# A change to a kernel

A Trainium2 kernel in Tile for eight cores. Each change is traced through the code before it is run; then its result is given, and at the end why.

## The inputs

From the reference program:

~~~python
D_MODEL = 2048
BATCH = 1
SEQ = 512
DEPTH = 1
S5_WIDTH = D_MODEL // 4
S5_GROUP = 16
S5_GROUPS = S5_WIDTH // S5_GROUP
S5_STATE = 64
S5_DT_MIN = 1e-3
S5_DT_MAX = 1e-1
POOL_WIDTH = D_MODEL // 4
POOL_WINDOWS = (2, 4, 8, 16)
POOL_NGROUPS = len(POOL_WINDOWS)
POOL_GROUP = POOL_WIDTH // POOL_NGROUPS
GLA_HEADS = 4
GLA_V_WIDTH = D_MODEL // 2
GLA_K_WIDTH = GLA_V_WIDTH // 2
GLA_DK = GLA_K_WIDTH // GLA_HEADS
GLA_DV = GLA_V_WIDTH // GLA_HEADS
GLA_GATE_RANK = 16
GLA_TAU = 16.0
GLA_CHUNK = 64
MIX_WIDTH = S5_WIDTH + POOL_WIDTH + GLA_V_WIDTH
IN_SPLITS = (S5_WIDTH, POOL_WIDTH, GLA_K_WIDTH, GLA_K_WIDTH, GLA_V_WIDTH, GLA_GATE_RANK, GLA_V_WIDTH)
IN_WIDTH = sum(IN_SPLITS)
D_FF = 5632
CONV_WIDTH = 3
PLE_DIM = 256
EPS = 1e-6
kernel_name = "hymba_s5_pool_gla_hybrid"
~~~

The reference program's inputs, by name, type and shape, before any split over the cores:

~~~text
x: bfloat16 [1, 512, 2048]
p: bfloat16 [1, 1, 512, 256]
norm_mix_w: bfloat16 [1, 2048]
w_in: bfloat16 [1, 2048, 4112]
s5_a_re: bfloat16 [1, 32, 64]
s5_a_im: bfloat16 [1, 32, 64]
s5_log_dt: bfloat16 [1, 32]
s5_b_re: bfloat16 [1, 32, 64, 16]
s5_b_im: bfloat16 [1, 32, 64, 16]
s5_c_re: bfloat16 [1, 32, 16, 64]
s5_c_im: bfloat16 [1, 32, 16, 64]
s5_d: bfloat16 [1, 512]
s5_w_glu: bfloat16 [1, 512, 512]
s5_b_glu: bfloat16 [1, 512]
pool_w: bfloat16 [1, 4, 128, 128]
pool_scale: bfloat16 [1, 512]
gla_w_a2: bfloat16 [1, 16, 512]
gla_b_a: bfloat16 [1, 512]
gla_norm_w: bfloat16 [1, 256]
w_out: bfloat16 [1, 2048, 2048]
norm_ffn_w: bfloat16 [1, 2048]
w_up: bfloat16 [1, 2048, 11264]
conv_w: bfloat16 [1, 3, 5632]
conv_b: bfloat16 [1, 5632]
w_down: bfloat16 [1, 5632, 2048]
norm_ple_w: bfloat16 [1, 2048]
w_ple: bfloat16 [1, 256, 2048]
w_pg: bfloat16 [1, 2048, 2048]
final_norm_w: bfloat16 [2048]
~~~

## The kernel

This version passes the check below. Parts that the changes do not touch are left out, as marked.

~~~python
import math
import ml_dtypes
import numpy as np
import concourse.bass as bass
from concourse import mybir
ALL = ("core_a", "core_b", "hbm")
HEAD = ("core_a", "core_b")
GROUPS = [list(range(8))]
BF = mybir.dt.bfloat16
F32 = mybir.dt.float32
I32 = mybir.dt.int32
U16 = mybir.dt.uint16
AF = mybir.ActivationFunctionType
ALU = mybir.AluOpType
AX = mybir.AxisListType
EPS = 1e-6
D = 2048
FF = 704
def input_shard_spec():
    return {
        "s5_a_re": (None, ALL, None),
        "s5_a_im": (None, ALL, None),
# ... lines 23 to 43 left out
def _bf(a):
    return np.ascontiguousarray(a, dtype=np.float32).astype(ml_dtypes.bfloat16)
def _constants():
# ... lines 47 to 69 left out
    c["cf"] = np.concatenate([np.tile(mult, (128, 1)), sg, -0.5 * one, math.pi / 2 * one], axis=1)
# ... lines 71 to 80 left out
NM = 81
def kernel(tc, ins, outs):
    nc = tc.nc
    V, A, P, T = nc.vector, nc.scalar, nc.gpsimd, nc.tensor
# ... lines 85 to 92 left out
    S = nc.sync
    LE, TS = "natural_log_exp_and_others", "silu_and_others"
# ... lines 95 to 98 left out
    ):
        def acc(name, shape=(128, 512), dt=F32):
            return pp.tile(list(shape), dt, name=name, tag="acc", bufs=5)
        def mix(name, shape=(128, 512), dt=F32):
            return pp.tile(list(shape), dt, name=name, tag="mix", bufs=3)
        def tmp(name, shape, dt=F32, bufs=1, tag=None):
            return sp.tile(list(shape), dt, name=name, tag=tag or name, bufs=bufs)
        def mm(out, lhsT, rhs, start, stop, **kw):
            return T.matmul(out, lhsT, rhs, start=start, stop=stop, **kw)
        class Exchange:
            def __init__(self, outs):
                self.cm = tc.collective(replica_groups=GROUPS, shared_outs=outs, sems=len(outs))
                self.cc = self.cm.__enter__()
                self.sems = list(self.cc.sems)
            def send(self, out, in_):
                recv = self.sems.pop(0)
                inc = self.cc.remote_dma_broadcast_einops(out, in_, remote_sem=recv, repeat="R p f -> S p R f")
                self.cc.wait_inc(recv, inc, acquire=[out])
                if not self.sems:
                    self.cm.__exit__(None, None, None)
                    current.pop()
        current = []
        def exchange(outs):
            current.append(Exchange(outs))
        def allgather(out, in_):
            if not current:
                exchange([out])
            current[-1].send(out, in_)
        ENG = mybir.EngineType
        with tc.manual_schedule(engines={ENG.PE, ENG.DVE, ENG.Activation, ENG.SP, ENG.Pool}):
            vra = wp.tile([64, 128], BF, name="vra")
            vrb = wp.tile([64, 128], BF, name="vrb")
# ... lines 131 to 133 left out
            xtt = [wp.tile([128, 2, D], BF, name=f"xt{h}", tag=f"M{h}") for h in range(2)]
            xt = [xtt[i // 2][:, i % 2, :] for i in range(4)]
            win = wp.tile([128, 16, 656], BF, name="win", tag="R1")
            wsrc = ins["w_in"][0].rearrange("(k p) n -> p k n", p=128)
            head = pid // 2
            def load_win(dst, off, n, pieces):
                st = 16 // pieces
                for i in range(pieces):
                    ks = slice(st * i, st * i + st)
                    s_ = wsrc[:, ks, bass.ds(off, n)] if not isinstance(off, int) else wsrc[:, ks, off:off + n]
                    S.dma_start(out=win[:, ks, dst:dst + n], in_=s_)
# ... lines 145 to 147 left out
            vrc = wp.tile([4, 128], BF, name="vrc")
            V.memset(vrc[:], 0.0)
            wa2 = wp.tile([16, 128], BF, name="wa2")
            ce = wp.tile([64, 960], BF, name="ce")
            cr = tmp("crep", [64, 512], BF, tag="mmsg", bufs=2)
            cst = wp.tile([128, 896], BF, name="cst")
# ... lines 154 to 173 left out
            def row(r, n, src):
                S.dma_start(out=vrb[r:r + n, 0:src.shape[-1]], in_=src)
            row(35, 4, ins["pool_scale"][0].rearrange("(k p) -> k p", p=128))
            row(39, 2, ins["norm_ffn_w"][0].rearrange("(k p) -> k p", p=128))
            row(41, 2, ins["norm_ple_w"][0].rearrange("(k p) -> k p", p=128))
# ... lines 179 to 182 left out
            ca = wp.tile([128, 256], BF, name="ca")
            cf = wp.tile([128, 84], F32, name="cf")
# ... lines 185 to 190 left out
            ldt = wp.tile([128, 4], BF, name="ldt")
            X0 = wp.tile([128, 4, 16], BF, name="X0")
            Y0 = wp.tile([128, 4, 16], BF, name="Y0")
            craw = wp.tile([64, 2, 128], BF, name="craw")
# ... lines 195 to 207 left out
            poolc = wp.tile([128, 20], F32, name="poolc")
            P.dma_start(out=poolc[:], in_=dram_pool[bass.ds(pidp, 1), :, :].rearrange("o p f -> (o p) f"))
            wglu = wp.tile([64, 8, 64], BF, name="wglu")
# ... lines 211 to 213 left out
            def wload(out, in_):
                ins = S.dma_start(out=out, in_=in_).ins
                if len(queue) >= depth[0]:
                    tc.add_manual_dep(ins, queue[-depth[0]].name, mybir.DependencyInfo(mybir.DependencyClass.Sync, mybir.DependencyReason.DATA), reason="load depth")
                queue.append(ins)
            plw = wp.tile([128, 4, 128], BF, name="plw")
            wload(out=plw[:], in_=ins["pool_w"][0].rearrange("g c d -> c g d"))
            wo = wp.tile([128, 8, 2, 256], BF, name="wo", tag="WO")
            wosrc = ins["w_out"][0]
            wopool = wp.tile([128, 4, 256], BF, name="wopool", tag="wopool")
# ... lines 224 to 227 left out
            xcol = wp.tile([128, 4, 256], BF, name="xcol")
            wload(out=xcol[:], in_=xin[:, bass.ds(pid * 256, 256)].rearrange("(t p) c -> p t c", p=128))
            fnw = wp.tile([128, 256], BF, name="fnw")
            wload(out=fnw[:], in_=ins["final_norm_w"][:].partition_broadcast(128))
            wup = wp.tile([128, 22528], BF, name="wup")
# ... lines 233 to 248 left out
            ptok = wp.tile([128, 4, 256], BF, name="ptok", tag="ptok")
            wload(out=ptok[:], in_=ins["p"][0, 0].rearrange("(t p) c -> p t c", p=128))
            wple = wp.tile([128, 2, 256], BF, name="wple")
            wload(out=wple[:], in_=ins["w_ple"][0].rearrange("(k p) c -> p k c", p=128))
            def run(*gens):
                live = list(gens)
                while live:
                    for g in list(live):
                        if next(g, "end") == "end":
                            live.remove(g)
            def rsqrt_pool(out, ss, n, inv):
                v = tmp("rq_v", [128, 8], bufs=2)
                V.tensor_scalar(v[:, 0:n], ss, inv, EPS, ALU.mult, ALU.add)
                with tc.high_priority():
                    P.tensor_tensor(out, v[:, 0:n], neghalf.to_broadcast([128, n]), ALU.pow)
            def rsqrt_steps(out, ss, n, inv):
                v = tmp("rn_v", [128, 8])
                V.tensor_scalar(v[:, 0:n], ss, inv, EPS, ALU.mult, ALU.add)
                yield
                i = tmp("rn_i", [128, 8], I32)
                V.tensor_scalar(i[:, 0:n], v[:, 0:n].bitcast(I32), 1, -1, ALU.arith_shift_right, ALU.bitwise_xor)
                yield
                V.tensor_scalar_add_int(i[:, 0:n], i[:, 0:n], 0x5F3759E0)
                yield
                y = i[:, 0:n].bitcast(F32)
                for it in range(2):
                    a = tmp("rn_a", [128, 8], bufs=2)
                    V.scalar_tensor_tensor(a[:, 0:n], y, -0.5, y, ALU.mult, ALU.mult)
                    yield
                    V.tensor_tensor(a[:, 0:n], a[:, 0:n], v[:, 0:n], ALU.mult)
                    yield
                    if it < 1:
                        y2 = tmp("rn_y", [128, 8], bufs=2)
                        o = y2[:, 0:n]
                    else:
                        o = out
                    V.scalar_tensor_tensor(o, a[:, 0:n], 1.5, y, ALU.add, ALU.mult)
                    yield
                    y = o
            def rsqrt_dve(out, ss, n, inv):
                run(rsqrt_steps(out, ss, n, inv))
            ones_f = wp.tile([128, 128], F32, name="ones_f")
            V.memset(ones_f[:], 1.0)
            ones_b = wp.tile([128, 1], BF, name="ones_b")
            V.memset(ones_b[:], 1.0)
            resett = wp.tile([128, 256], F32, name="resett")
# ... lines 295 to 297 left out
            identft = wp.tile([128, 128], F32, name="identft")
            V.tensor_copy(identft[:], ident)
            identf = identft[:]
            def bcast_mm(name, rs):
                ps = mix(name + "_ps")
                for t in range(2):
                    dg = tmp("bc_dg", [128, 128], bufs=2)
                    V.tensor_scalar(dg[:], identf, rs[:, t:t + 1], None, ALU.mult)
                    mm(ps[:, 128 * t:128 * t + 128], ones_f[:], dg[:], True, True)
                return ps
            def bcast_ev(name, ps):
                out = tmp(name, [128, 256], tag={"rshb1": "g_m"}.get(name))
                (V.tensor_copy if name == "rsxb0" else A.copy)(out[:], ps[:, 0:256])
                return out
            def bcast_tokens(name, rs):
                return bcast_ev(name, bcast_mm(name, rs))
            xTT = wp.tile([128, 20, 512], BF, name="xTT", tag="WD")
            xT = [xTT[:, 0:16, 256 * h:256 * h + 256] for h in range(2)]
            xsq = xTT[:, 16:20, :].rearrange("p a b -> p (a b)")
            rsx = [wp.tile([128, 2], F32, name=f"rsx{h}") for h in range(2)]
            ssx = [wp.tile([128, 2], F32, name=f"ssx{h}") for h in range(2)]
            rsxb = {}
            xtp = {}
            def head_of(g, n):
                for _ in range(n):
                    next(g, None)
                    yield
            def square(h, t):
                junk, src = (xsq, xt[t]) if h == 0 else (xT[1][:, 8:16, :], xt[2 + t].rearrange("p (a b) -> p a b", a=8))
                A.activation(junk, src, AF.Square, accum_out=ssx[h][:, t:t + 1])
            def xtrans(h, kgs, ts_):
                for kg in kgs:
                    if (h, kg) not in xtp:
                        xtp[h, kg] = acc(f"xtp{h}_{kg}", [128, 4, 256], BF)
                    for k in range(4):
                        kk = 4 * kg + k
                        for t in ts_:
                            T.transpose(xtp[h, kg][:, k, 128 * t:128 * t + 128], xt[2 * h + t][:, 128 * kk:128 * kk + 128], ident)
            def xevac_v(h, kg, c):
                n = c.stop - c.start
                V.tensor_tensor(xT[h][:, 4 * kg:4 * kg + 4, c], xtp[h, kg][:, :, c], vA[:, 4 * kg:4 * kg + 4].unsqueeze(2).to_broadcast([128, 4, n]), ALU.mult)
            def xevac_p(h, kg):
                P.tensor_tensor(xT[h][:, 4 * kg:4 * kg + 4, :], xtp[h, kg][:], vA[:, 4 * kg:4 * kg + 4].unsqueeze(2).to_broadcast([128, 4, 256]), ALU.mult)
            def xevac_a(h, kg, ks=range(4)):
                for k in ks:
                    A.activation(xT[h][:, 4 * kg + k, :], xtp[h, kg][:, k, :], AF.Copy, scale=vA[:, 4 * kg + k:4 * kg + k + 1])
            vA = wp.tile([128, 64], F32, name="vA")
            vB = wp.tile([128, 64], F32, name="vB")
            vC = wp.tile([128, 4], F32, name="vC")
            S1 = wp.tile([128, 4, 16], BF, name="S1")
            S2 = wp.tile([128, 4, 16], BF, name="S2")
            r8 = wp.tile([128, 4], F32, name="r8")
            sn = wp.tile([128, 4, NM], F32, name="sn")
            cs = wp.tile([128, 4, NM], F32, name="cs")
            gext = wp.tile([128, 4, 15, 16], BF, name="gext")
            gm2 = wp.tile([128, 4, 8, 16], BF, name="gm2")
            q1 = wp.tile([128, 4, 8, 16], BF, name="q1")
            q2 = wp.tile([128, 4, 8, 16], BF, name="q2")
            hT = wp.tile([128, 2, 4, 128], BF, name="hT")
            dvb = wp.tile([64, 1], BF, name="dvb")
            dv = wp.tile([128, 4], F32, name="dv")
            tz = wp.tile([128, 4, 128], BF, name="tz")
            dvid = tmp("dvid", [128, 4, 128], tag="ygg")
            out_t = wp.tile([128, 4, 4, 8, 16], F32, name="outt", tag="M2")
# ... lines 362 to 371 left out
            def bc(ap, n):
                return ap.unsqueeze(2).to_broadcast([128, 4, n])
            def red(dst, src, k):
                V.tensor_scalar(k, src, 1.0 / (2 * math.pi), 12582912.0, ALU.mult, ALU.add)
                V.tensor_scalar(k, k, 12582912.0, None, ALU.subtract)
                V.scalar_tensor_tensor(dst, k, -6.28125, src, ALU.mult, ALU.add)
                V.scalar_tensor_tensor(dst, k, -(2 * math.pi - 6.28125), dst, ALU.mult, ALU.add)
                V.tensor_scalar(dst, dst, 3.1415925, -3.1415925, ALU.min, ALU.max)
            def outer(e, dst, a, pa, b, pb, op):
                sh = [128, 4, 8, 16]
                o = 0 if e is V else 2
                u1, u2 = out_t[:, o], out_t[:, o + 1]
                e.tensor_tensor(u1, a.unsqueeze(2).to_broadcast(sh), pa.unsqueeze(3).to_broadcast(sh), ALU.mult)
                e.tensor_tensor(u2, b.unsqueeze(2).to_broadcast(sh), pb.unsqueeze(3).to_broadcast(sh), ALU.mult)
                e.tensor_tensor(dst, u1, u2, op)
            def late_vec():
                vbps = mix("vbps", [128, 64], BF)
                T.transpose(vbps[:], vrb[:], ident[0:64, 0:64])
                V.tensor_copy(vB[:], vbps[:])
            def rsxb_make(h):
                rsxb[h] = bcast_tokens(f"rsxb{h}", rsx[h])
            cmt = tmp("cmats", [128, 8, 4])
            A1, A2p, A2n = cmt[:, 0, :], cmt[:, 1, :], cmt[:, 2, :]
            NN = cmt[:, 3:5, :]
            P1, P2 = tmp("cP1", [128, 2, 4]), tmp("cP2", [128, 2, 4])
            FF2 = tmp("cF", [128, 2, 4])
            ZZ = tmp("cZ", [128, 2, 4, 16])
            ZS = tmp("cZS", [128, 2, 4, 16])
            XY = tmp("cXY", [128, 2, 4, 16])
# ... lines 401 to 417 left out
            def tables_em():
                e2, em = sm["e2"], sm["em"]
                V.tensor_scalar(e2, em, -1.0, 1.0, ALU.mult, ALU.add)
                V.reciprocal(e2, e2)
                V.scalar_tensor_tensor(em, em, 2.0, e2, ALU.mult, ALU.mult)
                V.tensor_scalar(sm["r1"], em, 1.0, None, ALU.add)
# ... lines 424 to 440 left out
            def tables_r8():
                P.tensor_tensor(r8[:], sm["r1"], sm["r1"], ALU.mult)
                P.tensor_tensor(r8[:], r8[:], r8[:], ALU.mult)
                P.tensor_tensor(r8[:], r8[:], r8[:], ALU.mult)
            def hT_part(i, eng):
                src = (gext, gm2)[i]
                ps = mix(f"gtp{i}", [128, 4, 128], BF)
                for g in range(4):
                    T.transpose(ps[:, g, :], src[:, g, 0:8, :].rearrange("p s c -> p (s c)"), ident)
                (A.copy if eng is A else V.tensor_copy)(hT[:, i, :, :], ps[:])
            def tz_part():
                tps = mix("tps", [128, 4, 128])
                for g in range(4):
                    for t in range(8):
                        mm(tps[:, g, 16 * t:16 * t + 16], gext[:, g, 7 - t:15 - t, :].rearrange("p s c -> p (s c)"), S1[:, g, :], True, True)
                V.tensor_tensor(tz[:], dvid[:], tps[:], ALU.add)
            Sstt = wp.tile([128, 2, 128], F32, name="Sst")
            vst = wp.tile([128, 4, 64], F32, name="vst")
            xc = wp.tile([128, 4, 65], BF, name="xc")
            xs = wp.tile([128, 4, 65], BF, name="xs")
            zp = wp.tile([128, 16 + 512], F32, name="zp")
# ... lines 462 to 465 left out
            hbg = wp.tile([64, 1], F32, name="hbg")
            mg = [wp.tile([128, 8, 516], U16, name=f"mg{h}", tag=f"M{h}") for h in range(2)]
            hg = [wp.tile([128, 2, 8, 258], U16, name=f"hg{h}", tag=("M2", "M0")[h]) for h in range(2)]
            NB = dict(skip_group_check=True)
            pz = {}
            def sp_part(h, k0, k1):
                if k0 == 0:
                    pz["sp", h] = acc(f"psp{h}", [128, 256])
                for k in range(k0, k1):
                    mm(pz["sp", h][:], win[:, k, 384:512], xT[h][:, k, :], k == 0, k == 15)
            def kq_part(h, i, k0=0, k1=16):
                if i == 1 and k0 == 0:
                    pz["kq", h] = acc(f"pkq{h}", [128, 2, 256])
                for k in range(k0, k1):
                    mm(pz["kq", h][:, i, :], win[:, k, 128 * i:128 * i + 128], xT[h][:, k, :], k == 0, k == 15)
            def win_part(h, nm, k0=0, k1=16):
                if nm == "sp":
                    ps = acc(f"psp{h}", [128, 256])
                    for k in range(16):
                        mm(ps[:], win[:, k, 384:512], xT[h][:, k, :], k == 0, k == 15)
                elif nm == "vg":
                    ps = acc(f"pvg{h}", [128, 2, 144]) if k0 == 0 else pz["vg", h]
                    for k in range(k0, k1):
                        for t in range(2):
                            mm(ps[:, t, :], xT[h][:, k, 128 * t:128 * t + 128], win[:, k, 512:656], k == 0 and t == 0, k == 15, **NB)
                elif nm == "kq":
                    ps = acc(f"pkq{h}", [128, 2, 256])
                    for i in (1, 0):
                        for k in range(16):
                            mm(ps[:, i, :], win[:, k, 128 * i:128 * i + 128], xT[h][:, k, :], k == 0, k == 15)
                else:
                    ps = acc(f"pr{h}", [128, 256]) if k0 == 0 else pz["r", h]
                    for k in range(k0, k1):
                        mm(ps[:], win[:, k, 256:384], xT[h][:, k, :], k == 0, k == 15)
                pz[nm, h] = ps
            zt = {}
            ygs = [None, xTT[0:64, 16:20, :].rearrange("p a b -> p (a b)").rearrange("p (r t) -> p r t", r=8)]
            def evac_sp(h):
                ub = tmp("ub", [64, 256], BF, bufs=2)
                V.tensor_tensor(ub[:], pz["sp", h][0:64, :], rsxb[h][0:64, :], ALU.mult)
                V.tensor_tensor(zp[64:128, 16 + 256 * h:272 + 256 * h], pz["sp", h][64:128, :], rsxb[h][64:128, :], ALU.mult)
                zt["ub", h] = ub
            def evac_vg(h):
                glt = tmp("glt", [128, 2, 16], BF, bufs=2)
                vb = tmp("vb", [128, 2, 128], BF, bufs=2)
                for t in range(2):
                    V.tensor_scalar(glt[:, t, :], pz["vg", h][:, t, 128:144], rsx[h][:, t:t + 1], None, ALU.mult)
                for t in range(2):
                    A.activation(vb[:, t, :], pz["vg", h][:, t, 0:128], AF.Copy, scale=rsx[h][:, t:t + 1])
                zt["glt", h], zt["vb", h] = glt, vb
# ... lines 516 to 623 left out
                def fma(out, a, c, b, m, op):
                    if E is V:
                        V.scalar_tensor_tensor(out, a, c, b, m, op)
                    else:
                        u = tmp("p_c", [128, 272], tag="sr")[q_, 0:a.shape[-1]]
                        E.tensor_tensor(u, a, c.to_broadcast([64, a.shape[-1]]), m)
                        E.tensor_tensor(out, u, b, op)
# ... lines 631 to 645 left out
            def gla_k(h):
                eb, en, el = zt["e", h]
                kd = tmp("kd", [128, 256], BF)
                kk = tmp("kk", [128, 256], BF)
                ks = tmp("ks", [128, 256])
                V.tensor_tensor(ks[:], pz["kq", h][:, 1, :], rsxb[h][:], ALU.mult)
                V.tensor_tensor(kk[:], ks[:], el[:], ALU.mult)
                V.tensor_tensor(kd[:], ks[:], en[:], ALU.mult)
                zt["k", h] = (kd, kk)
                yield
                kps = mix(f"kps{h}", [128, 2, 128], BF)
                for t in range(2):
                    T.transpose(kps[:, t, :], kk[:, 128 * t:128 * t + 128], ident)
                yield
                kkT = tmp("kkT", [128, 2, 128], BF)
                A.copy(kkT[:], kps[:])
                zt["kT", h] = kkT
                yield
            def gla_q(h):
                qd = tmp("qd", [128, 256], BF)
                qs = tmp("qs", [128, 256])
                V.tensor_tensor(qs[:], pz["kq", h][:, 0, :], rsxb[h][:], ALU.mult)
                V.scalar_tensor_tensor(qd[:], qs[:], 128.0 ** -0.5, zt["e", h][0][:], ALU.mult, ALU.mult)
                zt["gla", h] = (qd, zt["k", h][0], zt["kT", h])
                yield
            def gla_a(h):
                eb, en, el = zt["e", h]
                qd, kd, kkT = zt["gla", h]
                vb = zt["vb", h]
                vps_ = [mix(f"kvp{h}_{e}", [128, 2, 128]) for e in range(2)]
                for c in range(4):
                    t, o = c // 2, 64 * (c % 2)
                    mm(vps_[c % 2][:, t, :], kkT[o:o + 64, t, :], vb[o:o + 64, t, :], True, True)
                sps = mix(f"sps{h}", [128, 2, 128])
                scT = tmp("scT", [128, 2, 128], BF)
                for t in range(2):
                    mm(sps[:, t, :], kd[:, 128 * t:128 * t + 128], qd[:, 128 * t:128 * t + 128], True, True)
                yield
                zt["sb", h] = []
                for c in range(4):
                    if h + c > 0:
                        sb = tmp("sb", [128, 128], BF, bufs=4)
                        A.copy(sb[:], Sstt[:, c % 2, :])
                        zt["sb", h].append((c, sb))
                    if h == 0 or c < 3:
                        V.scalar_tensor_tensor(Sstt[:, 1 - c % 2, :], Sstt[:, c % 2, :], eb[:, 64 * c + 63:64 * c + 64], vps_[c % 2][:, c // 2, :], ALU.mult, ALU.add)
                    if c == 0:
                        V.tensor_tensor(scT[:], sps[:], gmask.unsqueeze(1).to_broadcast([128, 2, 128]), ALU.mult)
                    yield
                zt["scT", h] = scT
            def gla_silu(h):
                A.activation(zt["sr", h][:], zt["sr", h][:], AF.Silu)
            def gla_r(h):
                sr = tmp("sr", [128, 256])
                V.tensor_tensor(sr[:], pz["r", h][:], rsxb[h][:], ALU.mult)
                zt["sr", h] = sr
            def gla_b(h, msg):
                qd, vb, scT = zt["gla", h][0], zt["vb", h], zt["scT", h]
                ops = mix(f"ops{h}", [128, 256])
                for t in range(2):
                    mm(ops[:, 128 * t:128 * t + 128], vb[:, t, :], scT[:, t, :], t == 0, False, **NB)
                for c, sb in zt["sb", h]:
                    mm(ops[:, 64 * c:64 * c + 64], sb[:], qd[:, 64 * c:64 * c + 64], False, c == 3, **NB)
                osq = tmp("osq", [128, 256], BF)
                A.activation(osq[:], ops[:], AF.Square)
                V.scalar_tensor_tensor(msg[:, 0:256], ops[:], vC[:, 0:1], zt["sr", h][:], ALU.mult, ALU.mult)
                yield
                qps = mix(f"qps{h}", [128, 2])
                for t in range(2):
                    mm(qps[:, t:t + 1], osq[:, 128 * t:128 * t + 128], ones_b[:], True, True)
                V.tensor_copy(msg[:, 512:516].bitcast(F32), qps[:])
                yield
            def glu(h, msg, msgr):
                yg, yh = zt["y", h]
                lup = mix(f"lup{h}", [64, 256])
                for r in range(8):
                    mm(lup[:], wglu[:, r, :], yg[:, r, :], r == 0, r == 7)
                yield
                gt = tmp("gt", [64, 256], tag="ks")
                A.activation(gt[:], lup[:], AF.Tanh, bias=hbg[:], scale=0.5)
                yield
                V.scalar_tensor_tensor(msg[0:64, 256:512], gt[:], 1.0, yh[:], ALU.add, ALU.mult)
                allgather(mg[h][:], msgr[:])
                yield
            def pool_scale():
                P.tensor_tensor(wopool[:], wopool[:], vB[:, 35:39].unsqueeze(2).to_broadcast([128, 4, 256]), ALU.mult)
            plT = wp.tile([128, 4, 128], BF, name="plT")
            def pool_t():
                pps = mix("pps", [128, 4, 128], BF)
                for g in range(4):
                    T.transpose(pps[:, g, :], plw[:, g, :], ident)
                A.copy(plT[:], pps[:])
            def pool_w(r2, eng):
                ps = mix(f"wps{r2}", [128, 2, 256])
                for e in range(2):
                    mm(ps[64:128, e, :], plT[:, r2, 64 * e:64 * e + 64], wopool[:, r2, :], True, True)
                (A.copy if eng is A else V.tensor_copy)(wo[64:128, 2 * r2:2 * r2 + 2, 1, :], ps[64:128, :, :])
            hres = wp.tile([128, 4, 256], F32, name="hres")
            def transpose_out(msg, src, e, wcol, pool=None):
                ps = (pool or mix)("top", [128, 2, 128])
                for c in range(2):
                    T.transpose(ps[:, c, :], src[:, 128 * c:128 * c + 128], identf)
                for c in range(2):
                    V.tensor_scalar(msg[:, 128 * c:128 * c + 128], ps[:, c, :], vB[:, wcol + c:wcol + c + 1], None, ALU.mult)
            def sumsq_into(msg, src, e):
                junk = tmp("junk", [128, 256], BF)
                A.activation(junk[:], src, AF.Square, accum_out=msg[:, 256:258].bitcast(F32))
            wst = {}
            def wout_rh(h):
                G = mg[h][:].bitcast(BF)
                ss = tmp("m_ss", [128, 2, 4])
                part = G[:, :, 512:516].bitcast(F32).rearrange("p (g e) t -> p t g e", e=2)
                V.tensor_tensor(ss[:], part[:, :, :, 0], part[:, :, :, 1], ALU.add)
                rh = tmp("m_rh", [128, 2, 4])
                yield from rsqrt_steps(rh[:].rearrange("p a b -> p (a b)"), ss[:].rearrange("p a b -> p (a b)"), 8, 1.0 / 256)
                wst[h] = rh
                yield
            def wout_mm(h, e):
                G = mg[h][:].bitcast(BF)
                t = 2 * h + e
                tok = lambda c: slice(256 * c + 128 * e, 256 * c + 128 * e + 128)
                pr = mix(f"wor{t}", [128, 256])
                for r in range(8):
                    mm(pr[:], G[:, r, tok(1)], wo[:, r, 1, :], r == 0, r == 7)
                ph = [acc(f"woh{t}_{i}", [128, 2, 256]) for i in range(2)]
                for g in range(4):
                    for r in range(2):
                        mm(ph[g // 2][:, g % 2, :], G[:, 2 * g + r, tok(0)], wo[:, 2 * g + r, 0, :], r == 0, r == 1)
                wst[h, e] = (pr, ph)
# ... lines 775 to 787 left out
            def wout_send(h, e):
                msgr = wst[h, e]
                ht = hres[:, 2 * h + e, :]
                msg = msgr[:].bitcast(BF)
                transpose_out(msg, ht, e, 39)
                allgather(hg[h][:, e, :, :], msgr[:])
            fg0 = wp.tile([128, 3, 8, 512], BF, name="fg0", tag="R1")
# ... lines 795 to 798 left out
            halo = wp.tile([128, 6, 2], F32, name="halo")
            P.memset(halo[:], 0.0)
            def token_rs(G, name, n=2):
                ss = tmp("t_ss", [128, 2], bufs=2)
                V.tensor_reduce(ss[:, 0:n], G[:, :, :, 256:258].bitcast(F32).rearrange("p e r t -> p e (r t)"), AX.X, ALU.add)
                rs = tmp(name, [128, 2], bufs=2)
                rsqrt_pool(rs[:, 0:n], ss[:, 0:n], n, 1.0 / D)
                return rs
            fmt = {}
            rshb = {}
            def up_rs(h):
                rshb["rs", h] = token_rs(hg[h][:].bitcast(BF), "rsh")
            def up_rsb(h):
                rshb[h] = bcast_tokens(f"rshb{h}", rshb["rs", h])
            upps = {}
            def up_mm(h, i, part=None):
                G = hg[h][:].bitcast(BF)
                ps = upps[h, i] if part == 1 else acc(f"up{h}_{i}", [128, 2, 256])
                o = 128 * (i % 2)
                cols = ((o, 256 + o), (o, 256 + o), (0, 256) if i == 4 else (128,))[i // 2]
                for n, c in enumerate(cols):
                    for k in range(16 if part in (None, n) else 0):
                        mm(ps[:, n, :], wupv[i // 2][:, k, c:c + 128], G[:, :, k // 2, 128 * (k % 2):128 * (k % 2) + 128], k == 0, k == 15)
                upps[h, i] = ps
# ... lines 823 to 839 left out
                yield
                V.scalar_tensor_tensor(gc[q, :], gt[q, 1:257], wc[1], gc[q, :], ALU.mult, ALU.add)
                yield
                V.scalar_tensor_tensor(gc[q, :], gt[q, 0:256], wc[0], gc[q, :], ALU.mult, ALU.add)
                yield
                A.activation(gc[q, :], gc[q, :], AF.Silu)
                if h == 0:
                    V.tensor_copy(halo[q, i, :], gt[q, 256:258])
                yield
                V.tensor_tensor(gc[q, :], gc[q, :], rb[q, :], ALU.mult)
                yield
                if i % 2 == 0:
                    fmt[h] = tmp("fm", [128, 512], BF, bufs=2)
                fm = fmt[h]
                o = 256 * (i % 2)
                V.tensor_tensor(fm[q, o:o + 256], val, gc[q, :], ALU.mult)
                if i == 5:
                    V.tensor_copy(fm[64:128, o:o + 256], fm[0:64, o:o + 256])
                if i % 2 == 1:
                    allgather(fg[h][i // 2], fm[:])
            fgt = [wp.tile([128, 4, 256], BF, name=f"fgt{h}", tag=("wopool", "ptok")[h]) for h in range(2)]
            h2g = [wp.tile([128, 2, 8, 258], U16, name=f"h2g{h}", tag=("M1", "M2")[h]) for h in range(2)]
            plps = {}
            pT = wp.tile([128, 2, 512], BF, name="pT")
            def ple_t():
                for k in range(2):
                    ps = mix(f"ptp{k}", [128, 512], BF)
                    for t in range(4):
                        T.transpose(ps[:, 128 * t:128 * t + 128], ptok[:, t, 128 * k:128 * k + 128], ident)
                    A.copy(pT[:, k, :], ps[:])
            dst = {}
            def ple_mm(h):
                plp = mix(f"plp{h}", [128, 2, 256])
                plps[h] = plp
                for e in range(2):
                    t = 2 * h + e
                    for k in range(2):
                        mm(plp[:, e, :], pT[:, k, 128 * t:128 * t + 128], wple[:, k, :], k == 0, k == 1)
            def fgt_copy(h):
                tail = fg[h][2][:, :, 256:512].rearrange("p (m e) t -> p m e t", e=2)
                A.copy(fgt[h][0:64, :, :], tail[0:64, :, 0, :])
                A.copy(fgt[h][64:128, :, :], tail[64:128, :, 1, :])
            def down_mm(h, e, wd, i0=0, i1=6):
                F = fg[h]
                if i0 == 0:
                    dst[h, e] = acc(f"dn{h}_{e}", [128, 256])
                ps = dst[h, e]
                for i in range(i0, i1):
                    for r in range(8 if i < 5 else 4):
                        o = 256 * (i % 2) + 128 * e
                        lhs = F[i // 2][:, r, o:o + 128] if i < 5 else fgt[h][:, r, 128 * e:128 * e + 128]
                        mm(ps[:], lhs, wd[:, 8 * i + r, :], i == 0 and r == 0, i == 5 and r == 3)
            def down_comb(h, e):
                msgr = tmp("hmsg", [128, 258], U16, bufs=3)
                msg = msgr[:].bitcast(BF)
                ht = hres[:, 2 * h + e, :]
                V.tensor_tensor(ht, dst[h, e][:], ht, ALU.add)
                sumsq_into(msg, ht, e)
                dst[h, e] = msgr
            def down_send(h, e):
                msgr = dst[h, e]
                ht = hres[:, 2 * h + e, :]
                transpose_out(msgr[:].bitcast(BF), ht, e, 41, acc)
                allgather(h2g[h][:, e, :, :], msgr[:])
                V.scalar_tensor_tensor(ht, plps[h][:, e, :], 0.5, ht, ALU.mult, ALU.add)
            pgst = {}
            def pg_mm(h, e, wpg, k0=0, k1=16):
                G = h2g[h][:].bitcast(BF)
                ps = acc(f"pg{h}_{e}", [128, 256]) if k0 == 0 else pgst[h, e]
                for k in range(k0, k1):
                    o = 128 * (k % 2)
                    mm(ps[:], G[:, e, k // 2, o:o + 128], wpg[:, k, :], k == 0, k == 15)
                pgst[h, e] = ps
            def pg_rs(h, e):
                rs = token_rs(h2g[h][:, e:e + 1].bitcast(BF), "rsp", 1)
                rs2 = tmp("rsp2", [128, 1], bufs=2)
                V.tensor_scalar(rs2[:], rs[:, 0:1], 0.5, None, ALU.mult)
                pgst["rs", h, e] = rs2
            def pg_chain(h, e):
                t = 2 * h + e
                rs = pgst["rs", h, e]
                g_ = tmp("pg_g", [128, 256], tag=("g_b", "g_el")[e])
                A.activation(g_[:], pgst[h, e][:], AF.Tanh, scale=rs[:, 0:1])
                V.scalar_tensor_tensor(g_[:], plps[h][:, e, :], 0.5, g_[:], ALU.mult, ALU.mult)
                yield
                V.tensor_tensor(g_[:], g_[:], hres[:, t, :], ALU.add)
                yield
                msgr = tmp("omsg", [128, 258], U16, bufs=2)
                msg = msgr[:].bitcast(BF)
                junk = tmp("junk", [128, 256], BF)
                A.activation(junk[:], g_[:], AF.Square, accum_out=msg[:, 256:258].bitcast(F32))
                V.tensor_tensor(msg[:, 0:256], g_[:], fnw[:], ALU.mult)
                allgather(ogv[:, t, :, :], msgr[:])
                yield
            ros = {}
            def pg_fin_rs(t):
                og = ogv[:, t, :, :].bitcast(BF)
                ss = tmp("o_ss", [128, 1], bufs=4)
                V.tensor_reduce(ss[:], og[:, :, 256:258].bitcast(F32).rearrange("p r t -> p (r t)"), AX.X, ALU.add)
                ros[t] = tmp("o_rs", [128, 1], bufs=4)
                rsqrt_pool(ros[t][:], ss[:], 1, 1.0 / D)
            def pg_fin(t, parts=((0, 5, 8),)):
                og = ogv[:, t, :, :].bitcast(BF)
                ot = otv[t]
                ro = ros[t]
                for r0, r1, r2 in parts:
                    V.tensor_scalar(ot[:, r0:r1, :], og[:, r0:r1, 0:256], ro[:, 0:1], None, ALU.mult)
                    A.activation(ot[:, r1:r2, :], og[:, r1:r2, 0:256], AF.Copy, scale=ro[:, 0:1])
                    S.dma_start(out=outs[0][0][128 * t:128 * t + 128, 256 * r0:256 * r2], in_=ot[:, r0:r2, :].rearrange("p r c -> p (r c)"))
            full = slice(0, 256)
            pre, pim = md["pre"], md["pim"]
            xb, yb = XY[:, 0], XY[:, 1]
            A.preload_act_table_set(LE)
            xtrans(0, range(4), (0,))
            square(0, 0)
            V.tensor_copy(vra[32:40, 64:128], vra[32:40, 0:64])
            vaps = mix("vaps", [128, 64], BF)
            T.transpose(vaps[:], vra[:], ident[0:64, 0:64])
            V.tensor_copy(vA[:], vaps[:])
            xtrans(0, range(4), (1,))
            A.activation(sm["dt"], ldt[:], AF.Exp)
            V.tensor_tensor(sm["th"], aim, sm["dt"], ALU.mult)
            V.tensor_tensor(sm["xre"], are, sm["dt"], ALU.mult)
            V.tensor_tensor(md["rp"], mult[:, 0:16].unsqueeze(1).to_broadcast([128, 4, 16]), bc(sm["xre"], 16), ALU.mult)
            square(0, 1)
            A.activation(md["rp"], md["rp"], AF.Exp)
            red(sm["th"], sm["th"], redk4[:])
            xevac_v(0, 0, full)
            rv0 = tmp("rq_v", [128, 8], bufs=2)
            V.tensor_scalar(rv0[:, 0:2], ssx[0][:], 1.0 / D, EPS, ALU.mult, ALU.add)
            P.tensor_tensor(rsx[0][:], rv0[:, 0:2], neghalf.to_broadcast([128, 2]), ALU.pow)
            xevac_a(0, 1)
            xevac_a(0, 2)
            xevac_v(0, 3, full)
            V.tensor_tensor(sn[:], mult.unsqueeze(1).to_broadcast([128, 4, NM]), bc(sm["th"], NM), ALU.mult)
            red(sn[:], sn[:], redk[:])
            A.preload_act_table_set(TS)
            A.activation(sm["em"], sm["xre"], AF.Tanh, scale=0.5)
            A.activation(cs[:], sn[:], AF.Abs)
            A.activation(sn[:], sn[:], AF.Sin)
            A.activation(cs[:], cs[:], AF.Sin, scale=-1.0, bias=hpi)
            A.preload_act_table_set(LE)
            sp_part(0, 0, 16)
            rsxb_ps = bcast_mm("rsxb0", rsx[0])
            tables_pre()
            tables_em()
            tables_r8()
            P.memset(gext[:, :, 8:15, :], 0.0)
            rsxb[0] = bcast_ev("rsxb0", rsxb_ps)
            evac_sp(0)
            msgr0 = tmp("mmsg", [128, 516], U16, bufs=2)
            msg0 = msgr0[:].bitcast(BF)
            g_pool = pooling(0, msg0, P)
            run(head_of(g_pool, 2))
            g_s5 = s5(0)
            win_part(0, "vg", 0, 8)
            next(g_s5)
            next(g_s5)
            win_part(0, "vg", 8, 16)
            cps = mix("cps", [128, 2, 64], BF)
            for i in range(2):
                T.transpose(cps[:, i, :], craw[:, i, :], ident[0:64, 0:64])
            vcps = mix("vcps", [128, 4], BF)
            T.transpose(vcps[:], vrc[:], ident[0:4, 0:4])
            tables_f()
            outer(V, gext[:, :, 0:8, :], xb, pre[:, :, 0:8], yb, pim[:, :, 0:8], ALU.add)
            V.tensor_scalar(S1[:].rearrange("p g c -> p (g c)"), cps[:, 0, :], sgn, None, ALU.mult)
            V.tensor_scalar(S2[:].rearrange("p g c -> p (g c)"), cps[:, 1, :], -1.0, None, ALU.mult)
            V.tensor_copy(vC[:], vcps[:])
            V.tensor_copy(dvb[:], vC[0:64, 3:4])
            outer(P, q1[:], S1[:], pre[:, :, 8:16], S2[:], pim[:, :, 8:16], ALU.add)
            evac_vg(0)
            hT_part(0, A)
            g_gate = gate(0)
            run(head_of(g_gate, 2))
            outer(V, gm2[:], xb, pim[:, :, 0:8], yb, pre[:, :, 0:8], ALU.subtract)
            next(g_gate)
            kq_part(0, 1)
            next(g_gate)
            next(g_gate)
            dps = mix("dps", [128, 4])
            for g in range(4):
                mm(dps[:, g:g + 1], rep[:, g, :], dvb[:], True, True)
            V.tensor_copy(dv[:], dps[:])
            outer(P, q2[:], S2[:], pre[:, :, 8:16], S1[:], pim[:, :, 8:16], ALU.subtract)
            P.tensor_tensor(dvid[:], identf.unsqueeze(1).to_broadcast([128, 4, 128]), dv[:].unsqueeze(2).to_broadcast([128, 4, 128]), ALU.mult)
            hT_part(1, A)
            next(g_s5)
            next(g_gate)
            next(g_s5)
            next(g_s5)
            tz_part()
            V.tensor_scalar(hbg[:], vC[0:64, 2:3], 0.5, None, ALU.mult)
            kq_part(0, 0)
            next(g_s5)
            square(1, 0)
            run(g_gate)
            ygt = tmp("yg", [64, 8, 256], BF, tag="ygg")
            ygs[0] = ygt[:]
            exchange([ygs[0], mg[0][:], hg[0][:, 0], ygs[1], hg[0][:, 1]])
            run(g_pool)
            next(g_s5)
            next(g_s5)
            g_k = gla_k(0)
            next(g_k)
            next(g_s5)
            win_part(0, "r")
            next(g_s5)
            next(g_s5)
            run(head_of(g_k, 2))
            next(g_s5)
            xtrans(1, (0, 1), (0, 1))
            late_vec()
            next(g_s5)
            A.preload_act_table_set(TS)
            run(gla_q(0))
            run(g_s5)
            pool_scale()
            square(1, 1)
            gla_r(0)
            gla_silu(0)
            g_a = gla_a(0)
            next(g_a)
            xtrans(1, (2, 3), (0, 1))
            g_rs = rsqrt_steps(rsx[1][:], ssx[1][:], 2, 1.0 / D)
            run(head_of(g_rs, 2))
            xevac_a(1, 0, (0, 1))
            run(head_of(g_a, 2), head_of(g_rs, 4))
            xevac_a(1, 0, (2,))
            run(head_of(g_a, 1), head_of(g_rs, 2))
            xevac_a(1, 0, (3,))
            run(g_a, g_rs)
            g_glu = glu(0, msg0, msgr0)
            next(g_glu)
            sp_part(1, 0, 4)
            next(g_glu)
            run(gla_b(0, msg0))
            next(g_glu)
            pool_t()
            rsxb_ps = bcast_mm("rsxb1", rsx[1])
            xevac_v(1, 1, full)
            xevac_a(1, 2)
            xevac_v(1, 3, full)
            rsxb[1] = bcast_ev("rsxb1", rsxb_ps)
            A.preload_act_table_set(LE)
            pool_w(0, A)
            sp_part(1, 4, 16)
            evac_sp(1)
            win_part(1, "vg", 0, 8)
            pool_w(1, V)
            msgr1 = tmp("mmsg", [128, 516], U16, bufs=2)
            msg1 = msgr1[:].bitcast(BF)
            run(pooling(1, msg1, P))
            g_s5 = s5(1)
            run(head_of(g_s5, 2))
            pool_w(2, A)
            next(g_s5)
            pool_w(3, A)
            wout_mm(0, 0)
            run(wout_rh(0))
            next(g_s5)
            run(head_of(g_s5, 2))
            next(g_s5)
            wout_mm(0, 1)
            win_part(1, "vg", 8, 16)
            run(wout_comb(0, 0), wout_comb(0, 1), head_of(g_s5, 1))
            kq_part(1, 1)
            wout_send(0, 0)
            wout_send(0, 1)
            evac_vg(1)
            kq_part(1, 0, 0, 8)
            g_gate = gate(1)
            run(head_of(g_s5, 2), head_of(g_gate, 2))
            next(g_s5)
            kq_part(1, 0, 8, 16)
            next(g_gate)
            next(g_gate)
            win_part(1, "r", 0, 8)
            next(g_gate)
            next(g_s5)
            next(g_gate)
            next(g_s5)
            win_part(1, "r", 8, 16)
            run(g_gate, g_s5)
            exchange([mg[1][:], fg[0][0], hg[1][:, 0], hg[1][:, 1], fg[0][1], fg[0][2]])
            up_mm(0, 0, 0)
            run(gla_k(1))
            up_mm(0, 0, 1)
            A.preload_act_table_set(TS)
            run(gla_q(1))
            gla_r(1)
            gla_silu(1)
            g_a = gla_a(1)
            next(g_a)
            up_rs(0)
            run(g_a)
            up_mm(0, 1, 0)
            up_rsb(0)
            g_glu = glu(1, msg1, msgr1)
            next(g_glu)
            next(g_glu)
            run(gla_b(1, msg1))
            next(g_glu)
            up_mm(0, 1, 1)
            wd = wp.tile([128, 44, 256], BF, name="wd", tag="WD")
            dsrc = ins["w_down"][0].rearrange("(r x) c -> r x c", r=8)
            depth[0] = 2
            for i in range(10):
                rs_, o = slice(4 * (i % 2), 4 * (i % 2) + 4), 128 * (i // 2)
                wload(out=wd[:, 4 * i:4 * i + 4, :], in_=dsrc[rs_, o:o + 128, :].rearrange("r p c -> p r c"))
            dtail = dsrc[:, 640:704, :].rearrange("(m e) q c -> e q m c", e=2)
            for e in range(2):
                wload(out=wd[64 * e:64 * e + 64, 40:44, :], in_=dtail[e])
            run(up_ev(0, 0))
            up_mm(0, 2)
            wout_mm(1, 0)
            g_e = up_ev(0, 1)
            run(head_of(g_e, 4))
            run(wout_rh(1), g_e)
            wout_mm(1, 1)
            run(wout_comb(1, 0), wout_comb(1, 1))
            up_mm(0, 3)
            run(up_ev(0, 2))
            wout_send(1, 0)
            wout_send(1, 1)
            up_mm(0, 4)
            run(up_ev(0, 3))
            up_mm(0, 5)
            up_mm(1, 0)
            up_rs(1)
            g_e = up_ev(0, 4)
            run(head_of(g_e, 3))
            up_rsb(1)
            run(g_e)
            wpg = wp.tile([128, 16, 256], BF, name="wpg", tag="WO")
            for c in range(4):
                wload(out=wpg[:, 4 * c:4 * c + 4, :], in_=ins["w_pg"][0][512 * c:512 * c + 512, :].rearrange("(k p) c -> p k c", p=128))
            run(up_ev(0, 5))
            for i in range(1, 6):
                up_mm(1, i)
                run(up_ev(1, i - 1))
                if i == 3:
                    fgt_copy(0)
                    ple_t()
            run(up_ev(1, 5))
            down_mm(0, 0, wd)
            ple_mm(0)
            down_comb(0, 0)
            down_mm(0, 1, wd)
            fin = wp.tile([128, 12352], U16, name="fin", tag="R1")
            ogv = fin[:, 0:8256].rearrange("p (t r c) -> p t r c", t=4, r=8)
            otv = [b_.rearrange("p (r c) -> p r c", r=8) for b_ in (
                fin[:, 8256:10304].bitcast(BF), fin[:, 10304:12352].bitcast(BF), wup[:, 4096:6144], wup[:, 6144:8192])]
            exchange([h2g[0][:, 0], h2g[0][:, 1], h2g[1][:, 0], ogv[:, 0], h2g[1][:, 1], ogv[:, 1], ogv[:, 2], ogv[:, 3]])
            down_send(0, 0)
            fgt_copy(1)
            ple_mm(1)
            down_comb(0, 1)
            down_mm(1, 0, wd, 0, 2)
            down_send(0, 1)
            down_mm(1, 0, wd, 2, 6)
            down_comb(1, 0)
            pg_mm(0, 0, wpg)
            pg_rs(0, 0)
            pg_rs(0, 1)
            down_send(1, 0)
            down_mm(1, 1, wd)
            run(pg_chain(0, 0))
            pg_fin_rs(0)
            down_comb(1, 1)
            pg_mm(0, 1, wpg, 0, 6)
            down_send(1, 1)
            pg_fin(0, ((0, 3, 8),))
            pg_mm(0, 1, wpg, 6, 16)
            pg_rs(1, 0)
            run(pg_chain(0, 1))
            pg_rs(1, 1)
            pg_mm(1, 0, wpg)
            run(pg_chain(1, 0))
            pg_mm(1, 1, wpg)
            run(pg_chain(1, 1))
            pg_fin_rs(1)
            pg_fin_rs(2)
            pg_fin(1)
            pg_fin(2)
            pg_fin_rs(3)
            pg_fin(3, ((0, 3, 4), (4, 7, 8)))
~~~

## The check

Each version is built for the chip and then run in the instruction-level simulator with its race detector on. The run must end, and the outputs must be finite and agree with the reference within bounds. A version can fail by a data race, a semaphore race, a deadlock, NaN or inf, wrong values, a read of memory that it has not written, or a refusal by the build. The simulator fills memory that was never written with NaN and refuses most reads of bytes that still belong to an earlier tile. Tile gives a tile its slot at its first write; tiles of one tag take their slots in the order in which the code first writes them, while other ready work may be reordered; a deadlock over slots is found when the kernel is built.

## Change 1, to the kernel above

~~~diff
--- before.py
+++ after.py
@@ -1037,53 +1037,54 @@
             ygt = tmp("yg", [64, 8, 256], BF, tag="ygg")
             ygs[0] = ygt[:]
             exchange([ygs[0], mg[0][:], hg[0][:, 0], ygs[1], hg[0][:, 1]])
+            next(g_s5)
+            next(g_s5)
+            g_k = gla_k(0)
+            next(g_s5)
+            xtrans(1, (0, 1), (0, 1))
+            next(g_k)
+            next(g_s5)
+            next(g_s5)
+            xevac_v(1, 0, full)
+            run(head_of(g_k, 2))
+            next(g_s5)
+            win_part(0, "r")
+            next(g_s5)
             run(g_pool)
-            next(g_s5)
-            next(g_s5)
-            g_k = gla_k(0)
-            next(g_k)
-            next(g_s5)
-            win_part(0, "r")
-            next(g_s5)
-            next(g_s5)
-            run(head_of(g_k, 2))
-            next(g_s5)
-            xtrans(1, (0, 1), (0, 1))
-            late_vec()
-            next(g_s5)
+            xevac_v(1, 1, full)
             A.preload_act_table_set(TS)
             run(gla_q(0))
             run(g_s5)
-            pool_scale()
             square(1, 1)
             gla_r(0)
             gla_silu(0)
+            late_vec()
+            pool_scale()
             g_a = gla_a(0)
             next(g_a)
+            sp_part(1, 0, 8)
             xtrans(1, (2, 3), (0, 1))
             g_rs = rsqrt_steps(rsx[1][:], ssx[1][:], 2, 1.0 / D)
             run(head_of(g_rs, 2))
-            xevac_a(1, 0, (0, 1))
+            xevac_a(1, 2, (0, 1))
             run(head_of(g_a, 2), head_of(g_rs, 4))
-            xevac_a(1, 0, (2,))
+            xevac_a(1, 2, (2,))
             run(head_of(g_a, 1), head_of(g_rs, 2))
-            xevac_a(1, 0, (3,))
+            xevac_a(1, 2, (3,))
             run(g_a, g_rs)
             g_glu = glu(0, msg0, msgr0)
             next(g_glu)
-            sp_part(1, 0, 4)
+            sp_part(1, 8, 12)
             next(g_glu)
             run(gla_b(0, msg0))
             next(g_glu)
             pool_t()
             rsxb_ps = bcast_mm("rsxb1", rsx[1])
-            xevac_v(1, 1, full)
-            xevac_a(1, 2)
             xevac_v(1, 3, full)
             rsxb[1] = bcast_ev("rsxb1", rsxb_ps)
             A.preload_act_table_set(LE)
             pool_w(0, A)
-            sp_part(1, 4, 16)
+            sp_part(1, 12, 16)
             evac_sp(1)
             win_part(1, "vg", 0, 8)
             pool_w(1, V)
~~~

### Trace

1. The diff, hunk by hunk.
   - It has one contiguous region, from `exchange([ygs[0], ...])` to `pool_w(1, V)`.
   - `run(g_pool)` moves from before the seventh `next(g_s5)` to after the thirteenth. It touches `zp`, `msg0[64:128, 256:512]` and tag "sr" through `p_c`.
   - `next(g_k)` moves one s5 step later (`kd`, `kk`, `ks`). `win_part(0, "r")` moves after `kps`/`kkT` (acc tile `pr0`).
   - `xtrans(1, (0, 1), (0, 1))` moves earlier (acc tiles `xtp1_0`, `xtp1_1`).
   - `xevac_v(1, 0, full)` replaces the three `xevac_a(1, 0, ...)` calls. `xevac_v(1, 1, full)` moves earlier.
   - `late_vec` (mix tile `vbps`, then `vB`) and `pool_scale` move after `gla_silu(0)`.
   - `xevac_a(1, 2)` splits into parts (0,1), (2,), (3,) in the old kg 0 places.
   - `sp_part(1, 0, 4)` and `(4, 16)` become (0, 8), (8, 12), (12, 16), and `psp1` opens before `xtp1_2`.

2. s5 step count. Before the hunk, `next(g_s5)` runs 2 + 1 + 2 + 1 = 6 times. The old hunk runs 2, 1, 2, 1, 1 = 7, up to 13, then `run(g_s5)`. The new hunk runs 2, 1, 2, 1, 1 = 7 as well. The generator reaches the same point before `preload_act_table_set(TS)`, so no s5 ScalarE work changes table set.

3. Sends. `Exchange.send` does `recv = self.sems.pop(0)`, so semaphores follow call order. The order is the s5(0) send, `glu(0)`, the `wout_send` pair with s5(1), and none of these swaps with another. Pooling's call sites show no allgather of its own; the pool half goes out in `allgather(mg[h][:], msgr[:])`. Each of the five entries keeps its consumer.

4. Does `msg0` still hold the pool half when sent? `run(g_pool)` precedes `run(gla_q(0))`, and the send is the third step of `g_glu`, after `run(gla_b(0, msg0))`. The missing half would be rows 64:128, columns 256:512, and `run(g_pool)` exhausts the generator, so it is written by then. `zp` columns 0 to 271 were filled by `evac_sp(0)`; `evac_sp(1)` writes 272 to 527 and still comes later.

5. Tag "sr", one buffer. `p_c` is `tag="sr"`; `gla_r(0)` takes it with `sr = tmp("sr", [128, 256])`. All `p_c` tiles of pooling(0) come before `gla_r(0)`, and `sr` is last read in `gla_b(0)`, before `pooling(1, msg1, P)`. No tile in that chain waits on a later one. Other tags in pooling and s5 are left out, so whether those two share a single slot cannot be read here.

6. gla_k(0). Step 1 reads `zt["e", 0]`, complete after `run(g_gate)`, plus `pz["kq", 0]` and `rsxb[0]`, both earlier. Steps 2 and 3 come from `head_of(g_k, 2)`: `kps` is written and then copied out with no s5 step between, as before. `gla_q(0)` needs `zt["k", 0]` and `zt["kT", 0]`, both set before it.

7. acc slots (five, in first-write order over the printed allocations). xtp0_0..3 take four, psp0 the fifth. pvg0 and pkq0 follow after xtp0 tiles are evacuated. New order: xtp1_0, xtp1_1, pr0, psp1, xtp1_2, xtp1_3, pvg1.
   - At `xtrans(1, (0, 1))`: pkq0, xtp1_0, xtp1_1 are live, three.
   - At `win_part(0, "r")`: xtp1_0 has been drained by `xevac_v(1, 0, full)`, so pkq0, xtp1_1, pr0 are live, three.
   - At `sp_part(1, 0, 8)`: `xevac_v(1, 1)` released xtp1_1, `gla_q(0)` pkq0, `gla_r(0)` pr0. Only psp1 is live.
   - At `xtrans(1, (2, 3))`: psp1, xtp1_2, xtp1_3 are live, three.
   - At `win_part(1, "vg", 0, 8)`: psp1 has been read by `evac_sp(1)` and xtp1_2 and xtp1_3 are drained.
   If slots rotate, psp1 reuses the bank of pvg0, read by `evac_vg(0)`; xtp1_2 that of pkq0; xtp1_3 that of xtp1_0. Each release precedes its reuse in program order. A cycle would need a release behind the reuse, and the printed tiles have none. During s5 steps 10 and 11, however, three printed accs are live instead of two; the body of s5 is left out and is not assumed to take acc tiles.

8. mix slots (three). `vbps` is written by `T.transpose(vbps[:], vrb[:], ...)` and copied at once. It is now after `run(g_s5)` and before `next(g_a)`, which takes two `kvp` tiles and `sps`, exactly three. `vbps` is released by its VectorE copy, so the third tile waits on an earlier instruction. Until `run(g_a, g_rs)` ends, the inserted `sp_part` and `xtrans` take only acc. `lup0` comes after.

9. Is each `xT[1]` slice written before `sp_part` reads it? k runs over `range(k0, k1)` with `start` at k == 0 and `stop` at k == 15.
   - k = 0..7 read kg 0 and 1: `xevac_v(1, 0, full)` writes 0:4 and `xevac_v(1, 1, full)` writes 4:8, both earlier.
   - k = 8..11 read kg 2: `xevac_a(1, 2, (0, 1))`, `(2,)` and `(3,)` write 8, 9, 10, 11 before `sp_part(1, 8, 12)`.
   - k = 12..15 read kg 3: `xevac_v(1, 3, full)` is before `sp_part(1, 12, 16)`.
   16 slices are each used once; `pz["sp", 1]` is set at k0 = 0 and reused.

10. Does the scratch of `square` destroy evacuated data? For h = 1 its junk is `xT[1][:, 8:16, :]`, kg 2 and 3. `square(1, 0)` and `square(1, 1)` both precede `xtrans(1, (2, 3))`, so kg 2 and 3 are evacuated after. kg 0 and 1, now written before `square(1, 1)`, lie at k = 0..7, outside the junk. Moving kg 2 earlier than `square(1, 1)` would have been fatal; this order avoids it.

11. The split accumulation. psp1 stays open across `gla_a`, transposes, `lup`, `ops` and `qps`. The Trainium skill's PSUM page says a `first_mm` matmul clears has_written bits over the whole 2 KiB bank in the quadrants it writes. A [128, 256] fp32 tile is padded to its own bank, and the matmuls in between write other live tiles, hence other banks. Only k == 0 of psp1 clears its bits, so the partial sum survives to k == 15.

12. Operands. `xevac_v(1, 0, full)` has one PSUM tensor and one SBUF broadcast and writes bf16 SBUF. The skill's PSUM page allows VectorE one tensor input from PSUM, and this has one. The shape is [128, 4, 256] on both sides; vA columns are 0:4. `xevac_a(1, 2)` uses vA columns 8..11, inside 64.

13. `vB` readers. `pool_scale` reads `vB[:, 35:39]` directly after `late_vec()`, and `pool_w(0, A)` reads the scaled `wopool` later. `wout_send` reads columns 39 and up, far later. Gate and pooling for half 0 ran before `late_vec` in the old order, so they could not read `vB` then. The s5 tail ran after it and is not printed, but its visible vectors (`dv`, `dvb`, `hbg`) come from `vC`.

14. Memory behind moved reads. `xt[2]` and `xt[3]` live in tag M1, whose next tile `mg[1]` is first received in the second exchange. `xtrans` and `square(1, 1)` have both read them by then. `ygs[1]` is `xTT[0:64, 16:20, :]`, outside the `xT[1]` slices 0:16. `win` in R1 is untouched until `fg0`.

15. Weighing. No new tile, operand kind or semaphore appears. The riskiest new access is `sp_part(1, 0, 8)`, reading kg 0 and 1 ahead of the other transposes; `xevac_v(1, 1, full)`, placed before `square(1, 1)`, closes it. The remaining doubt is a shared slot between the delayed pooling and s5 or gla_k in unprinted lines, which would show as a slot deadlock. The printed lines give no such cycle, so a pass is forecast.

Verdict before the run: it passes the check (chance of passing: 84 in 100).

### Result

The version passed the check.

## Why change 1 passed

A near version deadlocked:

~~~text
concourse.bass_interp.DeadlockException: Deadlock detected!
Tile vbps_851 (needed by I-852, InstMatmult from kernel.py::389) is waiting for a slot of tag 'mix' of pool 'ps' (bufs=3); all of that tag's slots are held by kvp0_0_814, kvp0_1_815, sps0_820.
Tile wd_1437 (needed by I-1438, InstDMACopy from kernel.py::215) is waiting for a slot of tag 'WD' of pool 'w' (bufs=1); all of that tag's slots are held by xTT_246.
If the tiles on a line above must be live at the same time, raise bufs= for their tag or give some of them another tag.
Core 0, ins I-853, InstTensorCopy from kernel.py::390 deadlocked waiting for instruction I-852, InstMatmult from kernel.py::389 to complete in instruction I-853
[cut]
~~~

From that version to this one:

~~~diff
--- before.py
+++ after.py
@@ -1059,10 +1059,10 @@
             gla_r(0)
             gla_silu(0)
+            late_vec()
+            pool_scale()
             g_a = gla_a(0)
             next(g_a)
             sp_part(1, 0, 8)
             xtrans(1, (2, 3), (0, 1))
-            late_vec()
-            pool_scale()
             g_rs = rsqrt_steps(rsx[1][:], ssx[1][:], 2, 1.0 / D)
             run(head_of(g_rs, 2))
~~~

The easiest place to break is tag 'mix', which has `bufs=3`. `next(g_a)` runs `gla_a(0)` to its first yield and first-writes two `kvp` tiles and `sps`, so all three slots are held. Their readers, `V.scalar_tensor_tensor(Sstt...)` and `V.tensor_tensor(scT[:], sps[:], ...)`, come only in the later `run(head_of(g_a, 2), ...)` and the `g_a` runs after it.

In the near version `late_vec()` stood between those two places. Its `T.transpose(vbps[:], vrb[:], ...)` needed a fourth slot. Its `V.tensor_copy(vB[:], vbps[:])` came ahead of the releasing reads on the same VectorE queue, which lies under `tc.manual_schedule`. The message says so: `vbps_851` waits for 'mix', held by `kvp0_0_814`, `kvp0_1_815`, `sps0_820`, and I-853 waits on I-852. That the holders' reads sit behind I-853 follows from the code; the message is cut. The `wd_1437` line is likely a consequence.

Here `late_vec()` precedes `g_a = gla_a(0)`, so the copy releasing `vbps` comes before the three tiles are needed. The rule comes from code and message: a tile must not be first written while all slots of its tag are held by tiles whose releasing reads are queued behind that tile's own consumer. The pass settles nothing about the chip.

The trace in hindsight. The forecast was right, and step 8 decided it: `vbps` is copied out before `gla_a(0)` takes "exactly three" slots. Step 15 named `sp_part(1, 0, 8)` as the riskiest access, yet the near run broke on 'mix'.

Step 4 is false in "`zp` columns 0 to 271 were filled by `evac_sp(0)`": the slice `16 + 256 * h:272 + 256 * h` fills 16 to 271, on partitions 64 to 127; the writer of columns 0 to 15 is not printed.

The s5 and pooling bodies are left out, so steps 5, 7 and 13 closed on printed lines only. The pass settles the doubts about a shared slot with the delayed pooling, three live acc tiles at s5 steps 10 and 11, and s5 reading `vB`.

To carry over. When a call that takes a pool slot is moved between the steps of a generator under a manual schedule, count the slots of its tag still held there, and, if all are held, check that at least one holder can be released without waiting for the new tile's first write, its consumer, or work queued behind either.
